# A change to a kernel

A Trainium2 kernel in Tile for eight cores. Each change is traced through the code before it is run; then its result is given, and at the end why.

## The inputs

From the reference program:

~~~python
D_MODEL = 1024
BATCH = 1
SEQ = 256
DEPTH = 1
DEC_BATCH = 1
DEC_SEQ = 2048
PAST_LEN = 128
N_ATTN_HEADS = 4
QK_DIM = 64
V_DIM = 2 * QK_DIM
ATTN_WIDTH = N_ATTN_HEADS * V_DIM
QK_WIDTH = N_ATTN_HEADS * 2 * QK_DIM
N_FOURIER_GROUPS = 4
FOURIER_GROUP_DIM = 128
FOURIER_WIDTH = N_FOURIER_GROUPS * FOURIER_GROUP_DIM
MIX_WIDTH = ATTN_WIDTH + FOURIER_WIDTH
IN_WIDTH = 2 * QK_WIDTH + ATTN_WIDTH + FOURIER_WIDTH
D_FF = -(-8 * D_MODEL // (3 * 256)) * 256
ROPE_THETA = 10000.0
Q_BLOCK = 128
LN_EPS = 1e-5
ALPHA = (2 * DEPTH) ** 0.25
BETA = (8 * DEPTH) ** -0.25
N_MOD = 6
kernel_name = 'hymba_fnet_diffattn_deepnorm_encoder'
_drawn_inputs = setup_float32
def setup_float32(seed: int = 0) -> dict:
    key = jax.random.key(0)
    ks = jax.random.split(key, 24)
    nrm = lambda k, shape, s: jax.random.normal(k, shape, jnp.float32) * s
    w_in = nrm(ks[4], (DEPTH, D_MODEL, IN_WIDTH), D_MODEL ** -0.5)
    v_scale = jnp.concatenate([jnp.ones((2 * QK_WIDTH,), jnp.float32),
                               jnp.full((ATTN_WIDTH,), BETA, jnp.float32),
                               jnp.ones((FOURIER_WIDTH,), jnp.float32)])
    w_in = w_in * v_scale
    return {
        'x_prompt': nrm(ks[0], (BATCH, SEQ, D_MODEL), 1.0),
        'x_sample': nrm(ks[1], (DEC_BATCH, DEC_SEQ, D_MODEL), 1.0),
        'c_prompt': nrm(ks[2], (BATCH, D_MODEL), 1.0),
        'c_sample': nrm(ks[3], (DEC_BATCH, D_MODEL), 1.0),
        'w_ada': nrm(ks[5], (DEPTH, D_MODEL, N_MOD * D_MODEL), 0.1 * D_MODEL ** -0.5),
        'b_ada': nrm(ks[6], (DEPTH, N_MOD * D_MODEL), 0.01),
        'w_in': w_in,
        'lambda_q1': nrm(ks[7], (DEPTH, QK_DIM), 0.1),
        'lambda_k1': nrm(ks[8], (DEPTH, QK_DIM), 0.1),
        'lambda_q2': nrm(ks[9], (DEPTH, QK_DIM), 0.1),
        'lambda_k2': nrm(ks[10], (DEPTH, QK_DIM), 0.1),
        'subln_g': 1.0 + nrm(ks[11], (DEPTH, V_DIM), 0.02),
        'w_fourier': nrm(ks[12], (DEPTH, N_FOURIER_GROUPS, FOURIER_GROUP_DIM, FOURIER_GROUP_DIM), FOURIER_GROUP_DIM ** -0.5),
        'w_out': nrm(ks[13], (DEPTH, MIX_WIDTH, D_MODEL), BETA * MIX_WIDTH ** -0.5),
        'ln1_g': 1.0 + nrm(ks[14], (DEPTH, D_MODEL), 0.02),
        'ln1_b': nrm(ks[15], (DEPTH, D_MODEL), 0.02),
        'w_gate': nrm(ks[16], (DEPTH, D_MODEL, D_FF), BETA * D_MODEL ** -0.5),
        'w_up': nrm(ks[17], (DEPTH, D_MODEL, D_FF), BETA * D_MODEL ** -0.5),
        'w_down': nrm(ks[18], (DEPTH, D_FF, D_MODEL), BETA * D_FF ** -0.5),
        'ln2_g': 1.0 + nrm(ks[19], (DEPTH, D_MODEL), 0.02),
        'ln2_b': nrm(ks[20], (DEPTH, D_MODEL), 0.02),
    }
def setup_float32(seed=0):
    import zlib
    import numpy as np
    out = dict(_drawn_inputs(seed))
    spreads = {}
    factors = {'lambda_q1': 31.712,
     'lambda_k1': 49.64,
     'lambda_q2': 24.467,
     'lambda_k2': 38.392,
     'subln_g': 61.69,
     'ln1_g': 23.651,
     'ln1_b': 23.459,
     'ln2_g': 23.545,
     'ln2_b': 24.214,
     'w_gate': 4.852,
     'w_up': 4.733,
     'w_down': 4.731}
    for name, (base, spread) in spreads.items():
        noise = np.random.default_rng([zlib.crc32(name.encode()), seed]).standard_normal(out[name].shape)
        drawn = base * np.exp(spread * noise) if base else spread * noise
        out[name] = __import__('jax').numpy.asarray(drawn.astype(out[name].dtype))
    for name, factor in factors.items():
        out[name] = (out[name] * factor).astype(out[name].dtype)
    return out
def setup_inputs():
    return {k: jnp.asarray(v).astype(jnp.bfloat16) for k, v in setup_float32(0).items()}
~~~

## The kernel

This version passes the check below. Parts that the changes do not touch are left out, as marked.

~~~python
import math
import ml_dtypes
import numpy as np
import concourse.bass as bass
from concourse import mybir
BF = mybir.dt.bfloat16
F32 = mybir.dt.float32
I32 = mybir.dt.int32
ALU = mybir.AluOpType
AF = mybir.ActivationFunctionType
AX = mybir.AxisListType
ALPHA = 2.0 ** 0.25
EPS = 1e-5
KORD = (3, 0, 4, 1, 5, 2, 6, 7)
GROUPS = [list(range(8))]
NFT = 22
LAM0 = 0.8 - 0.6 * math.exp(0.0)
def input_shard_spec():
    return {}
def _core_tables():
    f32 = np.float64
    tab = np.zeros((8, 128, 1440), f32)
# ... lines 23 to 67 left out
C_ID, C_PM, C_CC, C_SC, C_B, C_BP, C_SB, C_END = 0, 128, 256, 384, 512, 1536, 1600, 2624
# ... lines 69 to 101 left out
FOURIER_SCALE = 1.0 / math.sqrt(2048.0 * 128.0)
SQ_MAX = (2.0 - 2.0 ** -23) * 2.0 ** 47
R0 = 0
R3 = 69632
A_KV = 90112
A_P = 137440
LIMIT = 212863
def kernel(tc, ins, outs):
# ... lines 110 to 119 left out
    PE = nc.tensor.engine
    SP = nc.sync.engine
    with tc.tile_pool(name="big", bufs=1) as big, tc.tile_pool(name="ps", bufs=1, space=bass.MemoryType.PSUM) as ps, tc.manual_schedule(engines={PE, SP}):
        def at(shape, dt, off, name):
            return big.tile(shape, dt, offset=off, name=name)
        def pst(shape, dt, tag, bufs):
            return ps.tile(shape, dt, name="ps_" + tag, tag=tag, bufs=bufs)
        s_next = [0]
        def P2(shape=(128, 1024), dt=F32):
            k = (s_next[0] + 1) // 2 % 2
            s_next[0] = 2 * k + 2
            return ps.tile(list(shape), dt, offset=k * 4096, name="ps_s")
        P1 = lambda shape, dt=F32: pst(shape, dt, "m", 2)
        PO = lambda shape, dt=F32: pst(shape, dt, "o", 2)
        def region(base, end):
            cur = [base]
            def mk(shape, dt, name):
                n = int(np.prod(shape[1:])) * (2 if dt == BF else 4)
                n = (n + 31) // 32 * 32
                t = at(shape, dt, cur[0], name)
                cur[0] += n
                assert cur[0] <= end, (name, cur[0], end)
                return t
            mk.cur = cur
            return mk
        def layer(exact):
            F_ = region(A_P, LIMIT)
# ... lines 147 to 210 left out
            kall = at([128, 8, 1024], BF, A_KV, "kall")
            kpall = at([128, 8, 256], BF, A_KV + 16384, "kpall")
            vall = at([128, 8, 1032], BF, A_KV + 20480, "vall")
            vpr = at([32, 8, 516], BF, A_KV + 20480 + 16512, "vpr")
            vp2 = at([128, 2, 516], BF, A_KV + 20480 + 16512 + 8256, "vp2")
            A_ = region(R0, R3)
# ... lines 217 to 228 left out
            ksb = A_([128, 4, 256], BF, "ksb")
            kpsb = A_([128, 4, 64], BF, "kpsb")
            vsb = A_([128, 2, 4, 129], BF, "vsb")
            zr = A_([128, 2, 2, 512], BF, "zr")
# ... lines 233 to 235 left out
            AB = A_([128, 4, 2, 128], BF, "AB")
            B_ = region(a_at, a_h2)
# ... lines 238 to 250 left out
            H_ = region(a_h2, a_ln)
# ... lines 252 to 254 left out
            N_ = region(a_ln, a_th)
# ... lines 256 to 260 left out
            T_ = region(a_th, LIMIT)
# ... lines 262 to 268 left out
            Q_ = region(R3, A_KV)
# ... lines 270 to 277 left out
            coll1 = tc.collective(
                replica_groups=GROUPS,
                shared_outs=[g1r[:], g2r[:], kall[:], kpall[:], vall[:], vpr[:], zr[:], zrp[:]],
                sems=8,
            )
            w_in_v = ins["w_in"][0].rearrange("(k p) f -> p k f", p=128)
            def load_x():
                nc.sync.dma_start(out=xb[:].rearrange("p e d -> p (e d)"), in_=xs_v[bass.ds(pid, 1)].rearrange("o p d -> (o p) d"))
            def load_xp():
                for j in range(4):
                    nc.sync.dma_start(out=xp4[32 * j : 32 * j + 32, :], in_=xp_v[bass.ds(pid, 1), :, j * 256 : (j + 1) * 256].rearrange("o p d -> (o p) d"))
# ... lines 289 to 297 left out
            wA2 = at([128, 8, 512], BF, a_wk, "wA2")
            def gate(dst, src):
                nc.vector.tensor_copy(dst, src)
            def bcast_rows(dst, dst4, name):
                nc.sync.dma_start(out=dst[:], in_=ins[name][0].partition_broadcast(128))
                for j in range(4):
                    nc.sync.dma_start(out=dst4[32 * j : 32 * j + 32, :], in_=ins[name][0, j * 256 : (j + 1) * 256].partition_broadcast(32))
# ... lines 305 to 317 left out
            def rstd_of(var_ap, out_ap, tmp_ap, n, scale=1.0):
                nc.gpsimd.tensor_scalar(tmp_ap, var_ap, scale, EPS, ALU.mult, ALU.add)
                nc.gpsimd.tensor_tensor(out_ap, tmp_ap, nhalf[: tmp_ap.shape[0], :n], ALU.pow)
            def warm(n):
                pw = PO([128, 512])
                for _ in range(n):
                    nc.tensor.matmul(pw[:], ident, xb[:, 0, 0:512], start=True, stop=True)
            lnc = [0]
            def ln_bufs():
                lnc[0] += 1
                return lnsets[lnc[0] % 4]
            def layer_norm(dst, src, on_dve=False):
                st_s, st_m, st_r, st_v = ln_bufs()
                for i in range(2):
                    nc.vector.bn_stats(st_s[:, i, :], src[:, i * 512 : (i + 1) * 512])
                nc.vector.bn_aggr(st_m[:], st_s[:].rearrange("p a b -> p (a b)"))
                if on_dve:
                    nc.vector.tensor_scalar(st_v[:], st_m[:, 1:2], EPS, None, ALU.add)
                    nc.gpsimd.tensor_tensor(st_r[:], st_v[:], nhalf[:, :1], ALU.pow)
                else:
                    rstd_of(st_m[:, 1:2], st_r[:], st_v[:], 1)
                nc.vector.tensor_scalar(dst, src, st_m[:, 0:1], st_r[:], ALU.subtract, ALU.mult)
            def layer_norm4(dst, src, avg, bank=None):
                st_s, st_m, st_r, st_v = ln_bufs()
                nc.vector.bn_stats(st_s[:, 0, :], src)
                nc.vector.bn_aggr(st_m[:], st_s[:, 0, :])
                nc.vector.scalar_tensor_tensor(st_m[:, 1:2], st_m[:, 0:1], st_m[:, 0:1], st_m[:, 1:2], ALU.mult, ALU.add)
                yield
                pm = (bank or P1)([128, 2])
                nc.tensor.matmul(pm[:], avg, st_m[:], start=True, stop=True)
                nc.vector.tensor_copy(st_m[:], pm[:])
                nc.vector.scalar_tensor_tensor(st_v[:], st_m[:, 0:1], st_m[:, 0:1], st_m[:, 1:2], ALU.mult, ALU.subtract)
                rstd_of(st_v[:], st_r[:], st_v[:], 1, scale=-1.0)
                nc.vector.tensor_scalar(dst, src, st_m[:, 0:1], st_r[:], ALU.subtract, ALU.mult)
            def run(gen):
                for _ in gen:
                    pass
# ... lines 355 to 370 left out
            def mod_part2():
# ... lines 372 to 375 left out
                nc.vector.tensor_copy(mod2[:, 0:8, :].rearrange("p (r j) s -> p r j s", r=2), src[:, 2:4])
                nc.vector.tensor_scalar(mod2[:, 8:16, :].rearrange("p (r j) s -> p r j s", r=2), src[:, 4:6], 1.0, None, ALU.add)
                sel = lambda g, half, s: sel_t[:, (g * 4 + half * 2 + s) * 128 : (g * 4 + half * 2 + s) * 128 + 128]
                for half in range(2):
                    prw = P1([128, 512])
                    nc.tensor.matmul(prw[:], sel(0, half, 0), g2r[:], start=True, stop=True)
                    nc.vector.tensor_scalar(g1row[:, half * 512 : (half + 1) * 512], prw[:], 1.0, None, ALU.add)
                    yield
                prw = P1([128, 512])
# ... lines 385 to 395 left out
            SSZ = 2.0 ** -80
            def o_epilogue(u, po, of_ap, ss_ap):
                ors, ot = orss[u % 2], ots[u % 2]
                nc.vector.tensor_copy(osum[:, u, :], po[:, :, 128])
                nc.vector.reciprocal(ors[:], osum[:, u, :])
                nc.vector.tensor_scalar(ot[:], po[:, 1, 0:128], ors[:, 1:2], lam[:], ALU.mult, ALU.mult)
                nc.vector.scalar_tensor_tensor(of_ap, po[:, 0, 0:128], ors[:, 0:1], ot[:], ALU.mult, ALU.subtract)
                nc.vector.scalar_tensor_tensor(ot[:], of_ap, SSZ, of_ap, ALU.mult, ALU.mult, accum_out=ss_ap)
            def o_rstd(i, n):
                oss, orst, ofl = (x[i][:, :n] for x in (osss, orsts, ofls))
                nc.vector.tensor_scalar(ofl, oss, SQ_MAX, None, ALU.is_le)
                nc.gpsimd.tensor_scalar(orst, oss, SQ_MAX, 2.0 ** 73, ALU.min, ALU.mult)
                rstd_of(orst, orst, orst, n)
                nc.vector.tensor_tensor(orst, orst, ofl, ALU.mult)
                return orst
            def o_finish(t):
                orst = o_rstd(t, 4)
                nc.vector.tensor_tensor(onb[:], of[:], orst.unsqueeze(2).to_broadcast([128, 4, 128]), ALU.mult)
            def o_store(t):
                pt = pst([128, 4, 128], BF, "m", 2)
                for h in range(4):
                    nc.tensor.transpose(pt[:, h, :], onb[:, h, :], ident)
                nc.vector.tensor_scalar(mixT[:, 0:4, t * 128 : t * 128 + 128], pt[:], sub8[:], None, ALU.mult)
            def o_finish4():
                orst = o_rstd(2, 1)
                nc.vector.tensor_scalar(onb4[:], of4[:], orst, None, ALU.mult)
            def o_store4():
                pt = pst([128, 128], BF, "m", 2)
                nc.tensor.transpose(pt[:], onb4[:], ident)
                nc.vector.tensor_scalar(mixT[:, 0:4, 256:288], pt[:].rearrange("p (h q) -> p h q", h=4), sub8[:], None, ALU.mult)
            HALF = (slice(0, 64), slice(64, 128))
            def qk(t, h, kg, shift=False):
# ... lines 428 to 440 left out
            def pv(h, kg, e, po):
                for kk in range(4):
                    r, tt = (kg * 4 + kk) // 2, kk % 2
                    for c in range(2):
                        nc.tensor.matmul(po[:, c, 0:129], e[:, c, kk, :], vall[:, r, tt * 516 + h * 129 : tt * 516 + (h + 1) * 129],
                                         start=(kg == 0 and kk == 0 and c == 0), stop=(kg == 3 and kk == 3), skip_group_check=True)
            def o_unit(t, h, po):
                o_epilogue(t * 4 + h, po, of[:, h, :], osss[t][:, h : h + 1])
            HX = ((0, 0), (1, 0), (0, 32))
            def prompt_scores(shift=False):
                sc = P2()
                sv = sc[:].rearrange("p (c x) -> p c x", c=2)
                for h in range(4):
                    for rh in range(2):
                        for n, (kx, qx) in enumerate(HX):
                            for c in range(2):
                                pr = slice(c * 64, c * 64 + 64)
                                x0 = (h * 2 + rh) * 32
                                nc.tensor.matmul(sv[:, c, x0 : x0 + 32], kpr[pr, h, kx, rh * 128 : rh * 128 + 128], qpr[pr, h, qx : qx + 32], start=(n == 0), stop=(n == 2 and not shift), skip_group_check=True)
                        if shift:
                            for c in range(2):
# ... lines 462 to 467 left out
            def prompt_pv():
                po = PO([128, 2, 256])
                for rh in range(2):
                    for c in range(2):
                        for x in range(2):
                            for h in range(4):
                                j = h * 2 + rh
                                nc.tensor.matmul(po[32 * h : 32 * h + 32, c, 0:129], eph[:, x, c * 256 + j * 32 : c * 256 + (j + 1) * 32], vp2[:, rh, h * 129 : (h + 1) * 129],
                                                 start=(rh == 0 and c == 0 and x == 0), stop=(rh == 1 and x == 1), skip_group_check=True)
                o_epilogue(8, po, of4[:], osss[2][:, 0:1])
            def chain_a(t):
# ... lines 479 to 491 left out
            def chain_b(t):
                pzs = [pst([128, 4, 128], BF, "m", 2) for _ in range(2)]
                for d in range(8):
                    nc.tensor.transpose(pzs[d % 2][:, d // 2, :], yb[:, d * 128 : (d + 1) * 128], ident)
                for d in range(8):
                    dst = h2T[:, d, t * 128 : t * 128 + 128]
                    if d % 2:
                        nc.scalar.activation(dst, pzs[1][:, d // 2, :], AF.Identity, bias=mod2[:, d, 0:1], scale=mod2[:, 8 + d, 0:1])
                    else:
                        nc.vector.tensor_scalar(dst, pzs[d % 2][:, d // 2, :], mod2[:, 8 + d, 0:1], mod2[:, d, 0:1], ALU.mult, ALU.add)
            def chain4_a():
                pw = P1([128, 256])
                for ft in range(8):
                    for j in range(4):
                        nc.tensor.matmul(pw[32 * j : 32 * j + 32, :], mixT[:, ft, 256:288], w_out[:, ft, j * 256 : (j + 1) * 256], start=(ft == 0), stop=(ft == 7), skip_group_check=True)
                nc.vector.tensor_tensor(yb4[:], pw[:], g1p4[:], ALU.mult)
                nc.vector.scalar_tensor_tensor(yb4[:], xp4[:], ALPHA, yb4[:], ALU.mult, ALU.add)
                yield from layer_norm4(ztm4[:], yb4[:], mavg[:])
                nc.vector.tensor_tensor(ztm4[:], ztm4[:], ln1g4[:], ALU.mult)
                nc.vector.tensor_tensor(xp4[:], ztm4[:], ln1b4[:], ALU.add)
                yield from layer_norm4(yb4[:], xp4[:], mavg[:])
            def chain4_b():
                pz = pst([128, 2, 128], BF, "m", 2)
                for b in range(2):
                    nc.tensor.transpose(pz[:, b, :], yb4[:, b * 128 : (b + 1) * 128], ident)
                pzv = pz[:].rearrange("p b (j q) -> p j b q", j=4)
                dst = h2T[:, :, 256:288].rearrange("p (j b) q -> p j b q", j=4)
                def m2b(lo):
                    return mod2[:, lo : lo + 8, 1:2].rearrange("p (j b) s -> p j b s", j=4).to_broadcast([128, 4, 2, 32])
                nc.vector.tensor_tensor(dst, pzv, m2b(8), ALU.mult)
                nc.vector.tensor_tensor(dst, dst, m2b(0), ALU.add)
            gcount = [0]
            def up_mm(f0, nf, c0, n):
                pg = P2()
                for j in range(nf):
                    pair, jj = gu[f0 + j]
                    for w, wt in enumerate(pair):
                        for k in range(8):
                            nc.tensor.matmul(pg[:, w * 512 + j * n : w * 512 + (j + 1) * n], wt[:, k, jj * 128 : (jj + 1) * 128], h2T[:, k, c0 : c0 + n], start=(k == 0), stop=(k == 7))
                return pg
            def up_ew(pg, f0, nf, c0, n):
                t_, m_ = ths[gcount[0] % 2], mms[gcount[0] % 2]
                gcount[0] += 1
                w = nf * n
                nc.scalar.activation(t_[:, :w], pg[:, 0:w], AF.Tanh, scale=0.5)
                nc.vector.scalar_tensor_tensor(m_[:, :w], t_[:, :w], 1.0, pg[:, 0:w], ALU.add, ALU.mult)
                nc.vector.tensor_tensor(aT[:, f0 : f0 + nf, c0 : c0 + n], m_[:, :w].rearrange("p (f q) -> p f q", f=nf), pg[:, 512 : 512 + w].rearrange("p (f q) -> p f q", f=nf), ALU.mult)
            def up(*a):
                up_ew(up_mm(*a), *a)
            c0, cp, ff, mp = chain_a(0), chain4_a(), fourier_final(), mod_part2()
            fillers = {
                6: lambda: next(ff),
                7: lambda: run(ff),
                8: o_store4,
                9: lambda: next(mp),
                10: lambda: next(mp),
                11: lambda: next(mp),
                12: lambda: next(mp),
                13: lambda: next(mp),
                14: lambda: run(mp),
                20: lambda: o_store(0),
                21: lambda: run(c0),
                30: lambda: chain_b(0),
            }
            def neg_max():
                mxr = mx[:, :, 0:1]
                nc.vector.tensor_tensor(mx[:, :, 0:1], mx[:, :, 0:1], mx[:, :, 1:2], ALU.max)
                nc.vector.tensor_scalar(negm[:], mxr.rearrange("p c o -> p (c o)"), -1.0, None, ALU.mult)
                pn = P1([65, 128])
                for c in range(2):
                    row = slice(64 * c, 64 * c + 1)
                    nc.tensor.matmul(pn[row, :], negm[:, c : c + 1], ident, start=True, stop=True, skip_group_check=True)
                    nc.vector.tensor_copy(negrow[row, :], pn[row, :])
            def exact_attention():
                for t in range(2):
                    for h in range(4):
# ... lines 568 to 573 left out
                        neg_max()
                        po = PO([128, 2, 256])
                        for kg in range(4):
                            pv(h, kg, qk(t, h, kg, shift=True), po)
# ... lines 578 to 594 left out
            def attention():
                units = [(t, h, kg) for t in range(2) for h in range(4) for kg in range(4)]
                units.insert(4, ("p", 0, 0))
                first = lambda u: prompt_scores() if u[0] == "p" else qk(*u)
                ahead = [first(u) for u in units[:2]]
                yield
                pos = {}
                for i, (t, h, kg) in enumerate(units):
                    e = ahead.pop(0)
                    if i + 2 < len(units):
                        ahead.append(first(units[i + 2]))
                    if t == "p":
                        prompt_pv()
                        o_finish4()
                    else:
                        if kg == 0:
                            pos[t, h] = PO([128, 2, 256])
                        pv(h, kg, e, pos[t, h])
                        if kg == 3:
# ... lines 614 to 619 left out
            with coll1 as cc:
                s_g1, s_g2, s_k, s_kp, s_v, s_vp, s_z, s_zp = cc.sems
                nc.scalar.activation(ctmp[:], crow[:], AF.Tanh, scale=0.5)
                nc.vector.tensor_scalar(ctmp[:], ctmp[:], 0.5, 0.5, ALU.mult, ALU.add)
# ... lines 624 to 630 left out
                for j in range(2):
                    js = slice(j * 128, (j + 1) * 128)
                    for k in range(8):
                        for x in range(2):
                            nc.tensor.matmul(pm[:, j, :], wA1[:, k, js], csT[:, k, 32 * x : 32 * x + 2], start=(k == 0 and x == 0), stop=False)
                    nc.tensor.matmul(pm[:, j, :], b1[:, js], oneb[:, 0:2], start=False, stop=True)
                nc.scalar.copy(m1[:], pm[:])
                pr = P1([4, 128])
                nc.tensor.matmul(pr[:], m1[:].rearrange("p j s -> p (j s)"), identf[:], start=True, stop=True)
                nc.scalar.copy(rows1[:], pr[:])
                inc = cc.remote_dma_broadcast_einops(g1r[:], rows1[:], remote_sem=s_g1, repeat="R p c -> S (R p) c")
                cc.wait_inc(s_g1, inc, acquire=[g1r[:]])
                for t in range(2):
                    layer_norm(zt[:, t, :], xb[:, t, :], True)
# ... lines 645 to 653 left out
                nc.vector.tensor_copy(mavg[:], prope[:, 192:320])
                nc.vector.tensor_scalar(sum4[:], prope[:, 192:194], 4.0, None, ALU.mult)
                zpa, zpb = P2((128, 3, 256), BF), P2((128, 5, 256), BF)
                zrow = lambda d: zpa[:, d] if d < 3 else zpb[:, d - 3]
                for t in range(2):
                    for d in KORD:
# ... lines 660 to 663 left out
                nc.vector.tensor_copy(mod1[:, 0:8, :].rearrange("p t s -> p (t s)"), pmod[:, 0:16])
                nc.vector.tensor_scalar(mod1[:, 8:16, :].rearrange("p t s -> p (t s)"), pmod[:, 16:32], 1.0, None, ALU.add)
                for d in KORD:
                    if d < 3:
                        nc.scalar.activation(hT[:, d, 0:256], zrow(d), AF.Identity, bias=mod1[:, d, 0:1], scale=mod1[:, 8 + d, 0:1])
                    else:
                        nc.vector.tensor_scalar(hT[:, d, 0:256], zrow(d), mod1[:, 8 + d, 0:1], mod1[:, d, 0:1], ALU.mult, ALU.add)
                lnp = layer_norm4(zp4[:], xp4[:], mavg[:], PO)
                next(lnp)
                run(lnp)
                zphv = zph[:].rearrange("p (j b) q -> p j b q", j=4)
                def m1b(lo):
                    return mod1[:, lo : lo + 8, 1:2].rearrange("p (j b) s -> p j b s", j=4).to_broadcast([128, 4, 2, 32])
                def prompt_h():
                    zpp = PO([128, 2, 128])
                    for b in range(2):
                        nc.tensor.transpose(zpp[:, b, :], zp4[:, b * 128 : (b + 1) * 128], identf[:])
                    zpv = zpp[:].rearrange("p b (j q) -> p j b q", j=4)
                    nc.vector.tensor_tensor(zphv, zpv, m1b(8), ALU.mult)
                    nc.vector.tensor_tensor(zphv, zphv, m1b(0), ALU.add)
                    nc.vector.tensor_copy(hT[:, :, 256:288], zph[:])
                    nc.vector.tensor_tensor(hT[:, :, 288:320], zph[:], hT[:, :, 256:288], ALU.subtract)
                def proj_fm(w, f, c0, n, pp=None):
                    if pp is None:
                        pp = P1([128, n])[:]
                    for n_, k in enumerate(KORD):
                        nc.tensor.matmul(pp, w(k, f), hT[:, k, c0 : c0 + n], start=(n_ == 0), stop=(n_ == 7))
                    return pp
                wKf = lambda k, f: wKs[f // 2][:, k, (f % 2) * 128 : (f % 2) * 128 + 128]
                wQf = lambda k, f: wQ[:, k, f * 128 : (f + 1) * 128]
                wUf = lambda k, f: wU[:, k, f * 128 : (f + 1) * 128]
                def rope_sample(w, write, joint=False):
                    def rot(i):
                        qr, t1, t2 = qraws[i % 3], t1s[i % 3], t2s[i % 3]
                        rp = PO([128, 256])
                        nc.tensor.matmul(rp[:], stat[:, C_PM : C_PM + 128], qr[:], start=True, stop=True)
                        nc.vector.tensor_tensor(t1[:], qr[:], tab[:, 0:256], ALU.mult)
                        nc.vector.tensor_tensor(t2[:], rp[:], tab[:, 288:544], ALU.mult)
                        write(i, t1, t2)
                    first = []
                    if joint:
                        first = [P1([128, 256])[:] for _ in range(2)]
                        for n_, k in enumerate(KORD):
                            for i in range(2):
                                nc.tensor.matmul(first[i], w(k, i), hT[:, k, 0:256], start=(n_ == 0), stop=(n_ == 7))
                    for i in range(4):
                        pp = first[i] if i < len(first) else proj_fm(w, i, 0, 256)
                        nc.scalar.copy(qraws[i % 3][:], pp)
                        if i > 1 and joint:
                            rot(i - 2)
                        elif i and not joint:
                            rot(i - 1)
                    if joint:
                        rot(2)
                    yield
                    rot(3)
                    yield
                def rope_prompt(w, dst_p):
                    pp = P1([128, 4, 64])
                    for i in range(4):
                        proj_fm(w, i, 256, 64, pp[:, i, :])
                    nc.scalar.copy(qk64[:], pp[:])
                    nc.vector.tensor_tensor(qkp[:], qk64[:, :, 0:32], qk64[:, :, 32:64], ALU.add)
                    yield
                    rp = PO([128, 4, 32])
                    nc.tensor.matmul(rp[:], prope[:, 64:192], qkp[:], start=True, stop=True)
                    nc.vector.tensor_tensor(qkt[:], rp[:], prope[:, 32:64].unsqueeze(1).to_broadcast([128, 4, 32]), ALU.mult)
                    nc.vector.tensor_tensor(qkp[:], qkp[:], prope[:, 0:32].unsqueeze(1).to_broadcast([128, 4, 32]), ALU.mult)
                    nc.vector.tensor_tensor(qkp[:], qkp[:], qkt[:], ALU.add)
                    nc.vector.tensor_copy(dst_p[:, :, 0:32], qkp[:])
                    nc.vector.tensor_tensor(dst_p[:, :, 32:64], qkp[:], dst_p[:, :, 0:32], ALU.subtract)
                def write_k(i, t1, t2):
                    nc.vector.tensor_tensor(ksb[:, i, :], t1[:], t2[:], ALU.add)
                def write_q(i, t1, t2):
                    nc.vector.tensor_tensor(qs[:, i].rearrange("p t q -> p (t q)"), t1[:], t2[:], ALU.add)
                rk = rope_sample(wKf, write_k, True)
                next(rk)
                for t in range(2):
                    pvv = P1([128, 512])
                    for k in range(8):
                        nc.tensor.matmul(pvv[:], hT[:, k, t * 128 : t * 128 + 128], wV[:, k, :], start=(k == 0), stop=(k == 7))
                        if t == 0 and k == 1:
                            next(rk)
                    if t == 0:
                        inc = cc.remote_dma_broadcast_einops(kall[:], ksb[:].rearrange("p h t -> p (h t)"), remote_sem=s_k, repeat="R p c -> S p R c")
                        cc.wait_inc(s_k, inc, acquire=[kall[:]])
                    if t == 0:
                        prompt_h()
                    nc.scalar.copy(vsb[:, t, :, 0:128], pvv[:].rearrange("p (h d) -> p h d", h=4))
                inc = cc.remote_dma_broadcast_einops(vall[:], vsb[:].rearrange("p t h d -> p (t h d)"), remote_sem=s_v, repeat="R p c -> S p R c")
                cc.wait_inc(s_v, inc, acquire=[vall[:]])
                for i in range(2):
                    pa = PO([128, 512])
                    nc.tensor.matmul(pa[:], stat[:, (C_CC, C_SC)[i] : (C_CC, C_SC)[i] + 128], wf[:].rearrange("p g d -> p (g d)"), start=True, stop=True)
                    nc.vector.tensor_scalar(AB[:, :, i, :], pa[:].rearrange("p (g d) -> p g d", g=4), FOURIER_SCALE, None, ALU.mult)
                rkp = rope_prompt(wKf, kpsb)
                next(rkp)
                pv4 = PO([128, 128])
                for k in range(8):
                    for j in range(4):
                        nc.tensor.matmul(pv4[32 * j : 32 * j + 32, :], hT[:, k, 256:288], wV[:, k, j * 128 : (j + 1) * 128], start=(k == 0), stop=(k == 7), skip_group_check=True)
                for j in range(4):
                    nc.scalar.copy(vpsb[:, j, 0:128], pv4[32 * j : 32 * j + 32, :])
                inc = cc.remote_dma_broadcast_einops(vpr[:], vpsb[:].rearrange("p h d -> p (h d)"), remote_sem=s_vp, repeat="R p c -> S p R c")
                cc.wait_inc(s_vp, inc, acquire=[vpr[:]])
                run(rkp)
                inc = cc.remote_dma_broadcast_einops(kpall[:], kpsb[:].rearrange("p h t -> p (h t)"), remote_sem=s_kp, repeat="R p c -> S p R c")
                cc.wait_inc(s_kp, inc, acquire=[kpall[:]])
                gate(wA2[0:1, 0, 0:1], kall[0:1, 0, 0:1])
                nc.sync.dma_start(out=wA2[:], in_=wada_v[:, :, bass.ds(pid * 512 + 2048, 512)])
                nc.sync.dma_start(out=b2[:], in_=ins["b_ada"][0, bass.ds(pid * 512 + 2048, 512)].partition_broadcast(2))
                nc.sync.dma_start(out=stat[:, C_B : C_BP + 64], in_=stat_tab[:, C_B : C_BP + 64])
                nc.sync.dma_start(out=sel_t[:], in_=stat_tab[:16, C_SB:C_END])
                vpr_v = vpr[:].rearrange("p (rh rl) c -> p rl rh c", rh=2)
                for rl in range(4):
                    nc.sync.dma_start(out=vp2[rl * 32 : rl * 32 + 32, :, :], in_=vpr_v[:, rl])
                for i, n in enumerate(("lambda_q1", "lambda_k1", "lambda_q2", "lambda_k2")):
                    nc.sync.dma_start(out=lamv[:, i, :], in_=ins[n][0].partition_broadcast(128))
                nc.sync.dma_start(out=sub_bf[:], in_=ins["subln_g"][:, :].rearrange("o p -> p o"))
                G = at([128, 2, 2, 512], BF, a_zt, "G")
                Zs = at([128, 2, 2, 512], BF, a_wa1, "Zs")
                for g in range(4):
                    nc.scalar.copy(uT[:, g, :], proj_fm(wUf, g, 0, 288))
                px = PO([1, 1])
                nc.tensor.matmul(px[:], xb[:, 0, 0:1], xb[:, 1, 0:1], start=True, stop=True)
                for t in range(2):
                    nc.scalar.mul(xb[:, t, :], xb[:, t, :], ALPHA)
                ABg = lambda g: AB[:, g].rearrange("p a d -> p (a d)")
                for t in range(2):
                    pg = P2()
                    for g in range(4):
                        nc.tensor.matmul(pg[:, g * 256 : (g + 1) * 256], uT[:, g, t * 128 : t * 128 + 128], ABg(g), start=True, stop=True)
                    nc.vector.tensor_copy(G[:, t].rearrange("p q (g d) -> p g q d", g=4), pg[:].rearrange("p (g q d) -> p g q d", g=4, q=2))
                pg4 = PO([128, 256])
                for g in range(4):
                    nc.tensor.matmul(pg4[32 * g : 32 * g + 32, :], uT[:, g, 256:288], ABg(g), start=True, stop=True, skip_group_check=True)
                for g in range(4):
                    nc.vector.tensor_copy(Gp[:, :, g * 128 : (g + 1) * 128], pg4[32 * g : 32 * g + 32, :].rearrange("p (q d) -> p q d", q=2))
                rq = rope_sample(wQf, write_q)
                next(rq)
                rqp = rope_prompt(wQf, qpr)
                next(rqp)
                run(rq)
                for t in range(2):
                    base = 576 + t * 384
                    pz = P2()
                    pz3 = pz[:].rearrange("p (a b) -> p a b", a=2)
                    Cm, Sm, Nm = (tab[:, base + i * 128 : base + (i + 1) * 128] for i in range(3))
                    nc.tensor.matmul(pz3[:, 0], Cm, G[:, t, 0], start=True, stop=False)
                    nc.tensor.matmul(pz3[:, 0], Sm, G[:, t, 1], start=False, stop=True)
                    nc.tensor.matmul(pz3[:, 1], Nm, G[:, t, 1], start=True, stop=False)
                    nc.tensor.matmul(pz3[:, 1], Sm, G[:, t, 0], start=False, stop=True)
                    nc.vector.tensor_copy(Zs[:, t].rearrange("p a b -> p (a b)"), pz[:])
                inc = cc.remote_dma_broadcast_einops(zr[:].rearrange("p a b c -> p (a b c)"), Zs[:].rearrange("p a b c -> p (a b c)"), remote_sem=s_z, rearrange="R (S a) x -> S (R a) x")
                cc.wait_inc(s_z, inc, acquire=[zr[:]])
                pz4 = PO([64, 512])
                Cm, Sm, Nm = (tab[:32, 1344 + i * 32 : 1344 + (i + 1) * 32] for i in range(3))
                for st, ((m0, s0), (m1_, s1)) in enumerate((((Cm, 0), (Nm, 1)), ((Sm, 1), (Sm, 0)))):
                    nc.tensor.matmul(pz4[0:32, :], m0, Gp[:, s0], start=(st == 0), stop=(st == 1), skip_group_check=True)
                    nc.tensor.matmul(pz4[32:64, :], m1_, Gp[:, s1], start=(st == 0), stop=(st == 1), skip_group_check=True)
                for a in range(2):
                    nc.vector.tensor_copy(Zps[:, a, :], pz4[32 * a : 32 * a + 32, :])
                inc = cc.remote_dma_broadcast_einops(zrp[:].rearrange("p b c -> p (b c)"), Zps[:].rearrange("p b c -> p (b c)"), remote_sem=s_zp, rearrange="R (S a) x -> S (R a) x")
                cc.wait_inc(s_zp, inc, acquire=[zrp[:]])
                run(rqp)
                for a in range(2):
                    for b in range(2):
                        nc.vector.tensor_scalar(mavg2[64 * a : 64 * a + 64, 64 * b : 64 * b + 64], identf[64 * a : 64 * a + 64, 64 * a : 64 * a + 64], 0.5, None, ALU.mult)
                for i in range(2):
                    nc.vector.tensor_tensor(lamp[:], lamv[:, 2 * i], lamv[:, 2 * i + 1], ALU.mult)
                    nc.vector.tensor_reduce(out=lams[:, i : i + 1], in_=lamp[:], axis=AX.X, op=ALU.add)
                nc.scalar.activation(lams[:], lams[:], AF.Exp)
                nc.vector.tensor_scalar(lam[:], lams[:, 0:1], lams[:, 1:2], LAM0, ALU.subtract, ALU.add)
                nc.vector.tensor_scalar(lam[:], lam[:], 1e28, -1e28, ALU.min, ALU.max)
                nc.vector.tensor_scalar(sub8[:], sub_bf[:], 1.0 - LAM0, None, ALU.mult)
                for h in range(4):
                    for x in range(2):
                        nc.gpsimd.tensor_copy(kpr[:, h, x, :].rearrange("p (r i) -> p r i", r=8), kpall[:, :, h * 64 + x * 32 : h * 64 + x * 32 + 32])
                att = attention()
                if exact:
                    att = iter(range(9))
                next(att)
                pm4 = P1([128, 512])
                for k in range(8):
                    rows = slice(32 * (k % 4), 32 * (k % 4) + 32)
                    nc.tensor.matmul(pm4[rows, :], csT[:, k, 0:32], wA2[:, k, :], start=(k < 4), stop=(k >= 4), skip_group_check=True)
                nc.scalar.copy(pmb[:], pm4[:])
                next(att)
                pm2 = P1([2, 512])
                nc.tensor.matmul(pm2[:], sum4[:], pmb[:], start=True, stop=True)
                nc.vector.tensor_tensor(rows2[:], pm2[:], b2[:], ALU.add)
                gate(w_out[0:1, 0, 0:1], rows2[0:1, 0:1])
                nc.sync.dma_start(out=w_out[:], in_=ins["w_out"][0].rearrange("(k p) f -> p k f", p=128))
                bcast_rows(ln1g, ln1g4, "ln1_g")
                bcast_rows(ln1b, ln1b4, "ln1_b")
                inc = cc.remote_dma_broadcast_einops(g2r[:], rows2[:], remote_sem=s_g2, repeat="R p c -> S (R p) c")
                cc.wait_inc(s_g2, inc, acquire=[g2r[:]])
            NB = (6, 6, 5, 5)
            gu, wo, f0 = [], R0, 0
            blocks = []
            for b, nf in enumerate(NB):
                pair = []
                for nm in ("w_gate", "w_up"):
                    pair.append((at([128, 8, nf * 128], BF, wo, f"{nm}{b}"), nm, f0, nf))
                    wo += nf * 2048
                gu += [([pp[0] for pp in pair], j) for j in range(nf)]
                blocks.append(pair)
                f0 += nf
            def load_block(b):
                for wt, nm, f, nf in blocks[b]:
                    v = ins[nm][0].rearrange("(k p) f -> p k f", p=128)
                    nc.sync.dma_start(out=wt[:], in_=v[:, :, f * 128 : (f + nf) * 128])
            gate(blocks[0][0][0][0:1, 0, 0:1], g2r[0:1, 0:1])
            for b in range(3):
                load_block(b)
            if exact:
                exact_attention()
                for f in fillers.values():
                    f()
            else:
                run(att)
                nc.vector.tensor_scalar(okc[:], osum[:].rearrange("p u c -> p (u c)"), 1e-17, None, ALU.is_ge)
                nc.vector.scalar_tensor_tensor(okc[:], osum[:].rearrange("p u c -> p (u c)"), 1e30, okc[:], ALU.is_le, ALU.mult, accum_out=okn[:])
            load_block(3)
# ... lines 888 to 891 left out
            up(0, 4, 0, 128)
            next(cp)
            up(4, 2, 0, 128)
            o_store(1)
            up(6, 2, 0, 128)
            run(chain_a(1))
            ln2 = region(a_wout, a_at)
            ln2g2 = ln2([128, 512], BF, "ln2g2")
# ... lines 900 to 907 left out
            x2q = ln2([128, 2, 256], BF, "x2q")
            def bcast_parts(dst, name, n):
                w = 1024 // n
                for j in range(n):
                    nc.sync.dma_start(out=dst[128 // n * j : 128 // n * (j + 1), :], in_=ins[name][0, j * w : (j + 1) * w].partition_broadcast(128 // n))
            bcast_parts(ln2g2, "ln2_g", 2)
            bcast_parts(ln2b2, "ln2_b", 2)
            bcast_parts(ln2g4, "ln2_g", 4)
            bcast_parts(ln2b4, "ln2_b", 4)
            HALVES = ((0, 0), (0, 1), (1, 1))
            def x2_pieces():
                for i, (t, a) in enumerate(HALVES):
                    for j in range(2):
                        nc.scalar.mul(x2[64 * j : 64 * j + 64, i, :], xb[64 * a : 64 * a + 64, t, j * 512 : (j + 1) * 512], ALPHA)
                for q in range(2):
                    for j in range(4):
                        nc.scalar.mul(x2q[32 * j : 32 * j + 32, q, :], xb[32 * q : 32 * q + 32, 1, j * 256 : (j + 1) * 256], ALPHA)
            up(8, 4, 0, 128)
            next(cp)
            up(12, 4, 0, 128)
            up(16, 4, 0, 128)
            run(cp)
            chain_b(1)
            up(20, 2, 0, 128)
# ... lines 932 to 935 left out
            gat = [at([128, 8, 512], BF, (a_dead, a_dead + 8192, a_dead)[i], f"gat{i}") for i in range(3)]
            gaq = [at([128, 8, 256], BF, (a_dead + 8192, a_dead + 12288, a_ln)[i], f"gaq{i}") for i in range(3)]
            outh_v = out_s[0].rearrange("(a p r t) (j c) -> t a j p r c", a=2, r=8, t=2, j=2)
            outq_v = out_s[0].rearrange("(a p r t) (j c) -> t a j p r c", a=4, r=8, t=2, j=4)
            outp_v = out_p[0].rearrange("(p r) (j c) -> j p r c", r=8, j=4)
            def send(cc, sem, dst, src):
                inc = cc.remote_dma_broadcast_einops(dst, src, remote_sem=sem, repeat="R p c -> S p R c")
                cc.wait_inc(sem, inc, acquire=[dst])
            def down_half(cc, i, sem):
                t, a = HALVES[i]
                tok = slice(t * 128 + a * 64, t * 128 + a * 64 + 64)
                pd = PO([128, 512])
                for ft in range(NFT):
                    for j in range(2):
# ... lines 950 to 959 left out
            def down_quarter(cc, q, sem, between=None):
                c0 = 256 if q == 0 else 128 + 32 * (q - 1)
                pd4 = PO([128, 256])
                for ft in range(NFT):
                    for j in range(4):
                        nc.tensor.matmul(pd4[32 * j : 32 * j + 32, :], aT[:, ft, c0 : c0 + 32], w_down[:, ft, j * 256 : (j + 1) * 256], start=(ft == 0), stop=(ft == NFT - 1), skip_group_check=True)
                    if between is not None and ft == 13:
                        run(between)
                if q == 0:
                    y = yb4
                    nc.vector.tensor_tensor(y[:], pd4[:], g2p4[:], ALU.mult)
                    nc.vector.scalar_tensor_tensor(y[:], xp4[:], ALPHA, y[:], ALU.mult, ALU.add)
                else:
                    y = yqs[q - 1]
                    nc.vector.tensor_tensor(y[:], pd4[:], g2s4[:], ALU.mult)
                    nc.vector.tensor_tensor(y[:], y[:], x2q[:, q - 1, :], ALU.add)
                st_s, st_m, st_r, st_v = ln_bufs()
                nc.vector.bn_stats(st_s[:, 0, :], y[:])
                nc.vector.bn_aggr(st_m[:], st_s[:, 0, :])
                nc.vector.scalar_tensor_tensor(st_m[:, 1:2], st_m[:, 0:1], st_m[:, 0:1], st_m[:, 1:2], ALU.mult, ALU.add)
                yield
                pm = P1([128, 2])
                nc.tensor.matmul(pm[:], mavg[:], st_m[:], start=True, stop=True)
                nc.vector.tensor_copy(st_m[:], pm[:])
                nc.vector.scalar_tensor_tensor(st_v[:], st_m[:, 0:1], st_m[:, 0:1], st_m[:, 1:2], ALU.mult, ALU.subtract)
                nc.vector.scalar_tensor_tensor(y[:], y[:], st_m[:, 0:1], ln2g4[:], ALU.subtract, ALU.mult)
                if q == 0:
                    rstd_of(st_v[:], st_r[:], st_v[:], 1, -1.0)
                else:
                    nc.scalar.activation(st_v[:], st_v[:], AF.Sqrt, bias=epst[:], scale=-1.0)
                    nc.vector.reciprocal(st_r[:], st_v[:])
                nc.vector.scalar_tensor_tensor(osq[q][:], y[:], st_r[:], ln2b4[:], ALU.mult, ALU.add)
                send(cc, sem, gaq[q][:], osq[q][:])
                for j in range(4):
                    dst = outp_v[j] if q == 0 else outq_v[1, q - 1, j]
                    (nc.scalar if q == 2 and j % 2 else nc.sync).dma_start(out=dst, in_=gaq[q][32 * j : 32 * j + 32])
            with tc.collective(replica_groups=GROUPS, shared_outs=[gat[0][:], gat[1][:]] + ([] if exact else [okall[:]]), sems=3) as cc:
                if not exact:
                    inc = cc.remote_dma_broadcast_einops(okall[:].unsqueeze(2), okn[:], remote_sem=cc.sems[2], repeat="R p c -> S p R c")
                    cc.wait_inc(cc.sems[2], inc, acquire=[okall[:]])
                d0, d1 = down_half(cc, 0, cc.sems[0]), down_half(cc, 1, cc.sems[1])
                next(d0)
                up(*ups_a[0])
                run(d0)
                next(d1)
                up(*ups_a[1])
                run(d1)
            for u in ups_a[2:]:
                up(*u)
            with tc.collective(replica_groups=GROUPS, shared_outs=[gat[2][:]] + [g[:] for g in gaq], sems=4) as cc:
                d2, dp, q0 = down_half(cc, 2, cc.sems[0]), down_quarter(cc, 0, cc.sems[1]), down_quarter(cc, 1, cc.sems[2])
                q1 = down_quarter(cc, 2, cc.sems[3], q0)
                next(d2)
                next(dp)
                up(*ups_b[0])
                run(d2)
                up(*ups_b[1])
                run(dp)
                for u in ups_b[2:]:
                    up(*u)
                next(q0)
                run(q1)
            if exact:
                return None
            nc.vector.tensor_reduce(out=okrow[:], in_=okall[:], axis=AX.X, op=ALU.add)
            pk = PO([1, 1])
            nc.tensor.matmul(pk[:], okrow[:], onef[:], start=True, stop=True)
            nc.vector.tensor_scalar(flag[:], pk[:], 8 * 18.0 * 128.0 - 0.5, None, ALU.is_lt)
            return flag
        flag = layer(False)
# ... lines 1030 to 1033 left out
~~~

## The check

Each version is built for the chip and then run in the instruction-level simulator with its race detector on. The run must end, and the outputs must be finite and agree with the reference within bounds. A version can fail by a data race, a semaphore race, a deadlock, NaN or inf, wrong values, a read of memory that it has not written, or a refusal by the build. The simulator fills memory that was never written with NaN and refuses most reads of bytes that still belong to an earlier tile. Tile gives a tile its slot at its first write; tiles of one tag take their slots in the order in which the code first writes them, while other ready work may be reordered; a deadlock over slots is found when the kernel is built.

## Change 1, to the kernel above

~~~diff
--- before.py
+++ after.py
@@ -707,7 +707,7 @@
                             for i in range(2):
                                 nc.tensor.matmul(first[i], w(k, i), hT[:, k, 0:256], start=(n_ == 0), stop=(n_ == 7))
                     for i in range(4):
-                        pp = first[i] if i < len(first) else proj_fm(w, i, 0, 256)
+                        pp = first[i] if i < len(first) else proj_fm(w, i, 0, 256, PO([128, 256])[:] if joint and i == 2 else None)
                         nc.scalar.copy(qraws[i % 3][:], pp)
                         if i > 1 and joint:
                             rot(i - 2)
@@ -766,9 +766,6 @@
                     nc.scalar.copy(vpsb[:, j, 0:128], pv4[32 * j : 32 * j + 32, :])
                 inc = cc.remote_dma_broadcast_einops(vpr[:], vpsb[:].rearrange("p h d -> p (h d)"), remote_sem=s_vp, repeat="R p c -> S p R c")
                 cc.wait_inc(s_vp, inc, acquire=[vpr[:]])
-                run(rkp)
-                inc = cc.remote_dma_broadcast_einops(kpall[:], kpsb[:].rearrange("p h t -> p (h t)"), remote_sem=s_kp, repeat="R p c -> S p R c")
-                cc.wait_inc(s_kp, inc, acquire=[kpall[:]])
                 gate(wA2[0:1, 0, 0:1], kall[0:1, 0, 0:1])
                 nc.sync.dma_start(out=wA2[:], in_=wada_v[:, :, bass.ds(pid * 512 + 2048, 512)])
                 nc.sync.dma_start(out=b2[:], in_=ins["b_ada"][0, bass.ds(pid * 512 + 2048, 512)].partition_broadcast(2))
@@ -784,6 +781,10 @@
                 Zs = at([128, 2, 2, 512], BF, a_wa1, "Zs")
                 for g in range(4):
                     nc.scalar.copy(uT[:, g, :], proj_fm(wUf, g, 0, 288))
+                    if g == 0:
+                        run(rkp)
+                        inc = cc.remote_dma_broadcast_einops(kpall[:], kpsb[:].rearrange("p h t -> p (h t)"), remote_sem=s_kp, repeat="R p c -> S p R c")
+                        cc.wait_inc(s_kp, inc, acquire=[kpall[:]])
                 px = PO([1, 1])
                 nc.tensor.matmul(px[:], xb[:, 0, 0:1], xb[:, 1, 0:1], start=True, stop=True)
                 for t in range(2):
@@ -848,6 +849,7 @@
                     rows = slice(32 * (k % 4), 32 * (k % 4) + 32)
                     nc.tensor.matmul(pm4[rows, :], csT[:, k, 0:32], wA2[:, k, :], start=(k < 4), stop=(k >= 4), skip_group_check=True)
                 nc.scalar.copy(pmb[:], pm4[:])
+                next(att)
                 next(att)
                 pm2 = P1([2, 512])
                 nc.tensor.matmul(pm2[:], sum4[:], pmb[:], start=True, stop=True)
@@ -990,9 +992,7 @@
                     nc.vector.reciprocal(st_r[:], st_v[:])
                 nc.vector.scalar_tensor_tensor(osq[q][:], y[:], st_r[:], ln2b4[:], ALU.mult, ALU.add)
                 send(cc, sem, gaq[q][:], osq[q][:])
-                for j in range(4):
-                    dst = outp_v[j] if q == 0 else outq_v[1, q - 1, j]
-                    (nc.scalar if q == 2 and j % 2 else nc.sync).dma_start(out=dst, in_=gaq[q][32 * j : 32 * j + 32])
+                nc.sync.dma_start(out=outp_v if q == 0 else outq_v[1, q - 1], in_=gaq[q][:].rearrange("(j p) r c -> j p r c", j=4))
             with tc.collective(replica_groups=GROUPS, shared_outs=[gat[0][:], gat[1][:]] + ([] if exact else [okall[:]]), sems=3) as cc:
                 if not exact:
                     inc = cc.remote_dma_broadcast_einops(okall[:].unsqueeze(2), okn[:], remote_sem=cc.sems[2], repeat="R p c -> S p R c")
~~~

### Trace

1. The hunks in order.
 - `rope_sample`: for `joint and i == 2` the projection's accumulator moves from tag "m" (`P1`) to tag "o" (`PO`), [128, 256] fp32.
 - `run(rkp)`, the `kpall` broadcast and `cc.wait_inc(s_kp, ...)` leave the place after the `vpr` broadcast.
 - The same three lines reappear inside the `uT` loop after g = 0.
 - One more `next(att)` between `pmb` and `pm2`.
 - `down_quarter`: four output DMAs of 32 partitions each become one on SP. Its source is `gaq[q][:].rearrange("(j p) r c -> j p r c", j=4)` and its destination is `outp_v` or `outq_v[1, q - 1]`.

2. Accumulator in "o", two slots. The K call is the only joint one.
 - `first` takes both "m" slots; i = 0 and 1 copy them to `qraws[0]` and `qraws[1]`.
 - i = 2 takes an "o" slot X, runs eight matmuls with `start=(n_ == 0)`, then copies X to `qraws[2]`; `rot(0)` takes the other slot Y.
 - i = 3 uses "m", freed by the copy of `first[0]`, and overwrites `qraws[0]` after `rot(0)` has read it.
 - `rot(1)` takes X after the i = 2 copy, `rot(2)` takes Y, and after the yield `rot(3)` takes X.

 Could PE wait for a slot whose release sits behind it? X is released by `nc.scalar.copy(qraws[i % 3][:], pp)`, which needs only the eight matmuls already ahead on PE. Y is released by the `t2` multiply, which needs `rp` and `tab`. No cycle forms. The tile is 1 KiB per partition, inside one bank, and `proj_fm` accepts it as `pp`. For Q, `joint` is false and `None` is passed, as before.

3. Late `run(rkp)`. The first `next(rkp)` has done the wK projection and `qkp`. The remainder reads `prope` and `qkp`, and writes `qkt` and `kpsb`.
 - Is wK read after `wA2` takes `a_wk`? No: every wK matmul is ahead of the generator's yield, and `gate(wA2...)` comes after that.
 - Do the tiles written in the gap cover the scratch? `rope_prompt(wQf, qpr)` uses `prope`, `qk64`, `qkp` and `qkt` still later in both versions, so they must survive this stretch. `kpsb` comes from the same bump allocator as `ksb`, `vsb` and `zr`. Some region constants are left out, but its next named overlay is the weight blocks at `R0`, gated on `g2r`.
 - Is `qkp` overwritten before use? `rqp` starts after the whole `uT` loop, so `run(rkp)` has finished.

4. `kpall` semaphore. `s_kp` has one broadcast and one wait, moved together. The vp2 loads now come ahead of it on SP; they need `vpr`, whose broadcast every core issues earlier. `gate(wA2...)` needs `kall`, also earlier. No core needs another's `kpall` before sending its own. The first reader, the GpSimd copy to `kpr`, still follows the wait. Remote order stays g1, k, v, vp, kp, z, zp, g2.

5. `rp` of `run(rkp)` takes an "o" slot between `pv4` and `px`. `pv4` is released by four scalar copies, all independent of later PE work. The uT copies release "m". This place closes.

6. Extra `next(att)`. The first call issues units 0 and 1. The placement of later yields is in left-out lines, so the exact reach of the third call cannot be fixed. If there is one yield per unit, call two does `qk(0,0,2)` and PV 0, and call three does `qk(0,0,3)` and PV 1.
 - `pos[0, 0]` holds one "o" slot; `pm4` and `pm2` use "m", and `pm4` is released by the copy to `pmb`.
 - PE then runs PV 1 before `pm2`; `vall` does not depend on `g2r`, so the `g2r` broadcast is delayed but not blocked.
 - The first filler is index 6, far off.
 - With `exact`, `iter(range(9))` gives three values without trouble.

 The exponent buffers' placement is left out and is not guessed at.

7. The output DMA: shapes. `outp_v` is [4, 32, 8, 256] (j p r c, with 256 = 32·8 rows and 1024 = 4·256 columns). `outq_v[1, q - 1]` drops t and a and is also [4, 32, 8, 256]. `gaq[q]` is [128, 8, 256] bf16, 4096 B per partition, and the view is [4, 32, 8, 256]. Element for element the intended mapping equals the old loop: j = 0 takes partitions 0 to 31, j = 3 takes 96 to 127. Ordering after arrival is still supplied by `acquire=[dst]` in `send`.

8. The same DMA: addressing. The source view's dim 0 steps 32 partitions, count 4; its dim 1 steps one partition, count 32. Are these two dims a legal way to name 128 partitions? The Trainium skill's DMA page says that an SBUF-side pattern whose non-leading dim steps whole partitions builds and runs but mis-addresses: the partition comes from dim 0 only, and later steps run inside that partition's row. The DRAM side has j stepping 256 elements and p stepping 8 rows of 1024, which do not fold into one step. No printed line restores a single partition dim. The printed loads that spread rows over partition blocks (`load_xp`, `bcast_rows`, `bcast_parts`, the vp2 loop over `rl`) use one DMA per block.

9. Numbers under that rule, for q = 0. At j = 0, p = 0 partition 0 is read correctly. At p = 1 the address is partition 0, 4096 B on. At p = 31 it is 126976 B on, ending 131072 B past the tile's start. The last j repeats this in partition 96. Only partitions 0, 32, 64 and 96 are touched, and 31 of every 32 row blocks come from bytes outside `gaq[0]`. The constants `a_dead` and `a_ln` are left out, so the exact victims cannot be named. The old slices `gaq[q][32 * j : 32 * j + 32]` kept all partitions in dim 0.

10. Weighing. Steps 2 to 6 show no fault in the printed lines. Step 8 does: the merged store reads past its own tile for all three quarters, first met at q = 0 on every schedule. A simulator that guards tile ownership should stop at that read; without the guard, the outputs would simply be wrong. A pass remains possible if the simulated DMA walks the flat view, in which case the riskiest access is this store, closed by the shape equality of step 7. The forecast is a read outside the tile's own bytes.

Verdict before the run: it reads memory that it has not written, or goes out of bounds (chance of passing: 38 in 100).

### Result

The version read memory that it had not written, or went out of bounds.

~~~text
concourse.bass_interp.WorkerFailure: Worker process crashed during simulation: 2 (exit code 1), 8 (exit code 1)
Worker 2 raised ValueError: gaq0_2257: access pattern [[65536, 4], [256, 256], [1, 256]] at element offset 0, with 2-byte elements, spans bytes [0, 131072) of each partition, counted from the tensor's first byte there, but the tensor's bytes there are [0, 4096). On trn2 a run past the end does not wrap into the next partition: it lands on whatever is allocated after the tensor in the same one. Keep the access inside the tensor, or allocate one tensor that covers the whole range
(The other workers' errors are in this exception's `raised`, and on stderr.)
~~~

## Trying a fix

Steps 8 and 9 found this fault. The message's pattern [[65536, 4], [256, 256], [1, 256]] on gaq0 spans 131072 bytes against the tile's 4096, as step 9 counted. The repair must name partitions in dim 0 only, so one store per block of 32 returns.

~~~diff
--- before.py
+++ after.py
@@ -993,5 +993,7 @@
                 nc.vector.scalar_tensor_tensor(osq[q][:], y[:], st_r[:], ln2b4[:], ALU.mult, ALU.add)
                 send(cc, sem, gaq[q][:], osq[q][:])
-                nc.sync.dma_start(out=outp_v if q == 0 else outq_v[1, q - 1], in_=gaq[q][:].rearrange("(j p) r c -> j p r c", j=4))
+                for j in range(4):
+                    dst = outp_v[j] if q == 0 else outq_v[1, q - 1, j]
+                    (nc.scalar if q == 2 and j % 2 else nc.sync).dma_start(out=dst, in_=gaq[q][32 * j : 32 * j + 32])
             with tc.collective(replica_groups=GROUPS, shared_outs=[gat[0][:], gat[1][:]] + ([] if exact else [okall[:]]), sems=3) as cc:
                 if not exact:
~~~

Each store again reads 32 partitions in dim 0 and 4096 bytes in each, inside its tile, and the original version ran these same lines. The remaining hunks stay: the "o" accumulator, the later kpall broadcast and the third next(att). The error came from a simulated run, so the build had already accepted them. The stores stand near the end, so most of the run was probably reached, but wrong values or a race reported later could still be hidden. Chance of passing: 88 in 100.

The patched version passed the check.

The run confirms that the four stores cure the fault: each keeps its 32 partitions in dim 0 and stays inside its tile. It gives up the merging of the output DMAs, one part of the change. The moved `kpall` send, the "o" accumulator and the third `next(att)` passed together, and none was tested alone. The patched version was not run on a chip.

## Why change 1 failed

The rule that decides it is the one on the Trainium skill's DMA page: the SBUF side takes its partitions from dim 0 alone, and later steps run on inside that partition. Before the change, the slice per block of 32 left only row and column dims after dim 0.

The fault is real on a chip too: the skill reports, measured on trn2, that such DMAs run and read unrelated bytes, so the outputs would be wrong there (not run).

The trace in hindsight. Step 8 decided it, and step 9's byte counts hold.

False in step 8: "p stepping 8 rows of 1024". That holds for `outp_v`; in `outq_v`, with r=8 and t=2, p steps 16 rows. The conclusion stands.

Step 3's "writes `qkt` and `kpsb`" is incomplete: the remainder also rewrites `qkp` twice.

Step 4's "ahead of it on SP" is a guess, as no printed line gives the broadcast's engine. Step 6 rested on left-out yields, as it said.

The first result refutes step 10's flat-walk doubt.

To carry over. When several DMAs over partition blocks are merged into one, write out the SBUF side's access pattern: every partition step must be in dim 0, and the later dims, counted from the access's start, must stay inside the tile's bytes in one partition. Matching shapes do not show this.
